# A change to a kernel

A Trainium2 kernel in Tile. Each change is traced through the code before it is run; then its result is given, and at the end why.

## The inputs

From the reference program:

~~~python
D_MODEL = 1024
BATCH = 1
SEQ = 512
DEPTH = 2
POOL_GROUPS = 4
POOL_WINDOWS = (2, 4, 8, 16)
POOL_WIDTH = 3 * D_MODEL // 8
POOL_GROUP_DIM = POOL_WIDTH // POOL_GROUPS
CONV_WIDTH = 3 * D_MODEL // 8
HEAD_DIM = 64
DIL_CONFIGS = ((128, 1), (512, 4), (2048, 16))
HEADS_PER_GROUP = 4
ATTN_HEADS = HEADS_PER_GROUP * len(DIL_CONFIGS)
ATTN_WIDTH = ATTN_HEADS * HEAD_DIM
ATTN_OUT_WIDTH = HEADS_PER_GROUP * HEAD_DIM
ROT_DIM = HEAD_DIM // 4
ROPE_THETA = 500000.0
QUERY_BLOCK = 128
N_BRANCHES = 3
IN_SPLITS = (POOL_WIDTH, CONV_WIDTH, CONV_WIDTH, CONV_WIDTH, ATTN_WIDTH, ATTN_WIDTH, ATTN_WIDTH, N_BRANCHES * D_MODEL)
IN_WIDTH = POOL_WIDTH + 3 * CONV_WIDTH + 3 * ATTN_WIDTH + N_BRANCHES * D_MODEL
MEM_LEN = 256
MEM_HEADS = 4
MEM_HEAD_DIM = D_MODEL // 8
MEM_WIDTH = MEM_HEADS * MEM_HEAD_DIM
D_FF = ((8 * D_MODEL // 3 + 127) // 128) * 128
CONV_K = 3
RMS_EPS = 1e-6
GRID_W = 64
CTX_LEN = 256
ROPE_THETA_2 = 10000.0
NORM_EPS = 1e-6
NEG_INF = -1e30
C_V = 64
def setup_inputs(seed=0):
    out = dict(first_inputs(seed))
    for name, value in second_inputs(seed + 1).items():
        if name != "x":
            out[name + "_2"] = value
    return out
def setup_inputs(seed=0):
    import zlib
    import numpy as np
    out = dict(_drawn_inputs(seed))
    spreads = {}
    factors = {'ada_b_2': 5.683,
     'norm_g_2': 3.206,
     'ab_sink_2': 64.0,
     'diff_lambda_2': 8.0,
     'diff_subln_g_2': 8.0,
     'mla_q_norm_g_2': 8.0,
     'mla_kv_norm_g_2': 7.593}
    for name, (base, spread) in spreads.items():
        noise = np.random.default_rng([zlib.crc32(name.encode()), seed]).standard_normal(out[name].shape)
        drawn = base * np.exp(spread * noise) if base else spread * noise
        out[name] = jnp.asarray(drawn.astype(out[name].dtype))
    for name, factor in factors.items():
        out[name] = (out[name] * factor).astype(out[name].dtype)
    return out
~~~

## The kernel

This version passes the check below. Parts that the changes do not touch are left out, as marked.

~~~python
import math
from contextlib import ExitStack
import numpy as np
import concourse.bass as bass
import concourse.tile as tile
from concourse import mybir
from concourse.masks import make_identity
from concourse._compat import with_exitstack
F32 = mybir.dt.float32
R = mybir.dt.float32r
BF = mybir.dt.bfloat16
I32 = mybir.dt.int32
# ... lines 13 to 16 left out
P = 128
S = 512
D = 1024
KC = D // P
DEPTH = 2
NF = 22
# ... lines 23 to 50 left out
    for _ in gen:
        pass
class Net:
    def __init__(self, tc, ctx, I, out):
        self.tc, self.nc, self.I, self.out = tc, tc.nc, I, out
# ... lines 56 to 58 left out
        self.ident = self.const.tile([P, P], F32, name="ident")
# ... lines 60 to 64 left out
    def pool(self, ctx, name, bufs=1, **kw):
        return ctx.enter_context(self.tc.tile_pool(name=name, bufs=bufs, reuse_waits="tile", **kw))
# ... lines 67 to 71 left out
        self.psum_pools(self.ringctx, ps=4)
    def psum(self, tag="ps"):
        pool, n = self.banks[tag]
        return pool.tile([P, 2, 512] if tag in ("ps", "S") else [P, 512], F32, name=tag, bufs=n)
    def copy(self, out, in_, scale=1.0):
        return self.nc.scalar.activation(out, in_, AF.Copy, scale=scale)
    def sub(self, out, a, b):
        return self.nc.vector.tensor_tensor(out, a, b, op=ALU.subtract)
    def split(self, hi, lo, src):
        self.copy(hi, src)
        self.sub(lo, src, f32(hi))
    def split_scaled(self, hi, lo, src, s):
        self.copy(hi, src, scale=s)
        self.nc.vector.scalar_tensor_tensor(lo, src, s, f32(hi), op0=ALU.mult, op1=ALU.subtract)
    def wload(self, src, pool=None):
        n = src.shape[1]
        pool = pool or self.wp
        raw = self.rawp.tile([P, 1024], F32, name="raw")
        hi = pool.tile([P, 1024], R, name="whi")
        lo = pool.tile([P, 1024], R, name="wlo")
        self.nc.sync.dma_start(raw[:, :n], src)
        self.split(hi[:, :n], lo[:, :n], raw[:, :n])
        return hi, lo
    def mm3(self, ps, l, r, first, last):
        mm = self.nc.tensor.matmul
        mm(ps, lhsT=l[0], rhs=r[0], start=first, stop=False)
        mm(ps, lhsT=l[0], rhs=r[1], start=False, stop=False)
        mm(ps, lhsT=l[1], rhs=r[0], start=False, stop=last)
# ... lines 100 to 120 left out
        ps = self.psum("ps" if "ps" in self.banks else "S")
        for kc in range(KC):
# ... lines 123 to 127 left out
    def prenorm(self, x, g, hT, t, shift=None, quick=False):
        h = self.big.tile([P, D], F32, name="big")
        r = self.rstd(x, junk=h.bitcast(BF))
        self.nc.vector.scalar_tensor_tensor(h, x, r, g, op0=ALU.mult, op1=ALU.mult)
        if shift is not None:
            (self.nc.vector if quick else self.nc.gpsimd).tensor_tensor(h, h, shift, op=ALU.add)
        self.to_T(h, hT, t)
    def postnorm(self, x, y, g, psum=False, last=False):
        stt = self.nc.vector.scalar_tensor_tensor
        r = self.rstd(y)
        yg = self.yg.tile([P, D], F32, name="yg")
        if psum and not last:
            stt(yg, y, r, g, op0=ALU.mult, op1=ALU.mult)
            self.nc.gpsimd.tensor_tensor(x, x, yg, op=ALU.add)
            return
        (self.nc.vector if last else self.nc.gpsimd).tensor_tensor(yg, y, g, op=ALU.mult)
        stt(x, yg, r, x, op0=ALU.mult, op1=ALU.add)
    def new_hT(self):
        return (self.hp.tile([P, KC, S], R, name="hThi"), self.hp.tile([P, KC, S], R, name="hTlo"))
    def new_hC(self):
        return (self.hcp.tile([P, KC, 256], R, name="hChi"), self.hcp.tile([P, KC, 256], R, name="hClo"))
    def lead1(self, name, l):
# ... lines 150 to 175 stand in the diff
            self.mm3(ps, (unit[0][:, c : c + w], unit[1][:, c : c + w]), (hT[0][:, kc, :n], hT[1][:, kc, :n]),
                     first and i == 0, last and i == len(kcs) - 1)
    def out_part(self, acts, wsrc, tiles, yps, first, last, epi):
        units = [self.wload(w) for w in wsrc]
# ... lines 180 to 188 left out
    def out_tiles(self, acts, units, tiles, epi):
        for t in tiles:
            ps = self.psum()
            for i, (a, u) in enumerate(zip(acts, units)):
                for hf in range(2):
                    c = slice(hf * 512, hf * 512 + 512)
                    self.mm3(ps[:, hf], self.at(a, t), (u[0][:, c], u[1][:, c]), i == 0, i == len(acts) - 1)
            epi(t, ps.rearrange("p a b -> p (a b)"))
# ... lines 197 to 202 left out
    def spill_x(self, write=True):
        d = self.xd.rearrange("(t p) d -> t p d", p=P)
        for t in range(4):
            if write:
                self.nc.sync.dma_start(d[t], self.x[t])
        self.xctx.close()
        return d if write else self.I["x"].rearrange("(j b) d -> b j d", b=4)
    def open_xc(self):
        self.xcctx = ExitStack()
        pool = self.pool(self.xcctx, "xc", side="right")
        self.xc = [pool.tile([P, D], F32, name=f"xc{t}") for t in range(2)]
# ... lines 214 to 216 left out
        nc, I = self.nc, self.I
# ... lines 218 to 251 left out
    def consts1(self):
        nc, I, c = self.nc, self.I, self.c1
        self.mask0 = c.tile([P, 7 * P], BF, name="mask0")
        self.mask12 = c.tile([P, 2 * P], BF, name="mask12")
        with self.tc.tile_pool(name="masktmp", bufs=1) as tp:
            m = tp.tile([P, 9 * P], F32, name="m")
            nc.sync.dma_start(m, I["mask1"])
            nc.vector.tensor_copy(self.mask0, m[:, : 7 * P])
            nc.vector.tensor_copy(self.mask12, m[:, 7 * P :])
        self.poolc = c.tile([P, 3, 2, 17], F32, name="poolc")
        nc.sync.dma_start(self.poolc, I["poolc"])
# ... lines 263 to 268 stand in the diff
            for kc in range(nk):
                w, k = ws[kc // 2], kc % 2
                self.mm3(ps, (hi[:, kc], lo[:, kc]),
                         (w[0][:, k * n : k * n + n], w[1][:, k * n : k * n + n]), kc == 0, kc == nk - 1)
                yield 1.27 * n
            evac(t, ps)
    def pipeline(self, items, fill, ns):
        for i in range(len(items) + 3):
            for d in (0, 2, 1, 3):
                if 0 <= i - d < len(items) and items[i - d][d] is not None:
                    items[i - d][d]()
            fill.run(ns)
    def ptile(self):
        self.turn = (self.turn + 1) % 3
        return self.yg.tile([P, D], F32, name="yg") if self.turn == 2 else self.big.tile([P, D], F32, name="big")
# ... lines 284 to 304 left out
        PT = self.ptp.tile([P, 6, P], F32, name="PT")[:, :nk]
# ... lines 306 to 318 left out
        nk = PTs[0].shape[1]
# ... lines 320 to 323 left out
        nc, W = self.nc, self.I["w_qkv"]
        tt = nc.vector.tensor_tensor
        for w, name in enumerate("qk"):
            tok = self.work.tile([P, 4, 384], F32, name="tok")
# ... lines 328 to 351 left out
    def items1(self, p, g, fill, oT):
        mm = self.nc.tensor.matmul
        sh = {}
        out = []
        def item(b, h):
# ... lines 357 to 373 left out
                st["P"], r = self.exps(st["s"], st["nm"], 768)
                self.norm_probs(st["P"], r)
            def tr():
                sh[b, h] = self.probs_T(st["P"], 6)
            def pv():
# ... lines 379 to 385 left out
                if b == 3:
                    self.copy(oT, sh["o"])
            return (qk, soft, tr, pv if h else None)
        return [item(b, h) for b in range(4) for h in range(2)]
    def shifts(self, dst, src, k):
        if k in (1, 2):
            return [(dst[:, k:4, :], src[:, 0 : 4 - k, :]), (dst[:, 0:k, 1:], src[:, 4 - k : 4, : P - 1])]
        j = k // 4
        return [(dst[:, :, j:], src[:, :, : P - j])]
    def conv3(self, c, u, w):
        nc = self.nc
        nc.scalar.activation(c, u, AF.Identity, scale=w[:, 2:3])
        for k in (1, 2):
            for d, s in self.shifts(c, u, k):
                nc.vector.scalar_tensor_tensor(d, s, w[:, 2 - k : 3 - k], d, op0=ALU.mult, op1=ALU.add)
    def conv_branch(self, l, hT, bT):
        nc, I = self.nc, self.I
        cw = self.work.tile([P, 3, 3], F32, name="cw")
        nc.sync.dma_start(cw, I["conv_b_w"][l])
        four = lambda ap: ap.rearrange("p (b j) -> p b j", b=4)
        for c in range(3):
            ts = []
            for i in range(3):
                ps = self.psum("p")
                yield from self.projT_steps(ps, self.wload(I["w_conv"][l, 3 * c + i]), hT)
                if i < 2:
                    t = self.t2.tile([P, 512], F32, name="t2")
                if i == 0:
                    self.copy(t, ps)
                    u = t
                elif i == 1:
                    nc.vector.tensor_tensor(u, u, ps, op=ALU.mult)
                    self.conv3(four(t), four(u), cw[:, c])
                    cv = t
                else:
                    nc.vector.tensor_tensor(bT[c], cv, ps, op=ALU.mult)
    def pool_in(self, l, hT, pooled):
        nc, I = self.nc, self.I
        for c in range(3):
            ps = self.psum("p")
            yield from self.projT_steps(ps, self.wload(I["w_pool"][l, c]), hT)
            new = lambda: self.t2.tile([P, 4, P], F32, name="t2")
            u = new()
            self.copy(u, ps.rearrange("p (b j) -> p b j", b=4))
            cur, keep = u, []
            for i, k in enumerate((1, 2, 4, 8)[: c + 2]):
                nxt = new()
                nc.gpsimd.tensor_copy(nxt, cur)
                for (d, s), (d0, _) in zip(self.shifts(nxt, cur, k), self.shifts(cur, cur, k)):
                    nc.gpsimd.tensor_tensor(d, d0, s, op=ALU.add)
                cur = nxt
                keep.append(nxt)
            t = new()
            pc = self.poolc[:, c]
            for i, s in enumerate(keep[-2:]):
                nc.vector.tensor_tensor(s[:, :, 0:4], s[:, :, 0:4], pc[:, i, 1:17].rearrange("p (b j) -> p b j", b=4), op=ALU.mult)
            nc.vector.scalar_tensor_tensor(t, keep[-2], pc[:, 0, 0:1], u, op0=ALU.mult, op1=ALU.subtract)
# ... lines 443 to 447 left out
        nc, I = self.nc, self.I
# ... lines 449 to 459 left out
    def projT_steps(self, ps, unit, hT):
        for kc in range(KC):
            c = slice(kc * P, (kc + 1) * P)
            self.mm3(ps, (unit[0][:, c], unit[1][:, c]), (hT[0][:, kc], hT[1][:, kc]), kc == 0, kc == KC - 1)
            yield 648
    def mix1(self, l, hT, lead):
        nc, I = self.nc, self.I
        with ExitStack() as ctx:
            cf = ExitStack()
            with ExitStack() as c2:
# ... lines 470 to 490 stand in the diff
                fill.add("pool", self.pool_out(l, pooled, aF))
                self.pipeline(self.items1(0, gs[0], fill, oF[0]) + self.items1(1, gs[1], fill, oF[1]), fill, 5800)
                fill.drain()
            self.open_ring()
            mp = self.pool(ctx, "mT", KC)
            with ExitStack() as c2:
# ... lines 497 to 502 left out
                aT, bT, oT = ([parts(f) for f in F] for F in (aF, bF, oF))
                cf.close()
                self.open_x(back)
                mT = []
                for d in range(KC):
# ... lines 508 to 512 left out
                        th = self.t2.tile([P, 512], F32, name="t2")
# ... lines 514 to 518 left out
                        n = self.t2.tile([P, 512], F32, name="t2")
# ... lines 520 to 523 left out
                    t = mp.tile([P, 2, 512], R, name="mT")
                    self.split_scaled(t[:, 0], t[:, 1], m, 0.5)
                    mT.append((t[:, 0], t[:, 1]))
            self.mem_tiles(l)
# ... lines 528 to 534 stand in the diff
        mp = self.pool(self.mctx, "mem", side="right")
        g = self.gain(self.I["norm_memkv"][l])
        self.mT = (mp.tile([P, KC, 256], R, name="mThi"), mp.tile([P, KC, 256], R, name="mTlo"))
        for t in range(2):
            m = self.yg.tile([P, D], F32, name="yg")
            self.nc.sync.dma_start(m, self.I["mem"][t * P : (t + 1) * P])
            self.prenorm(m, g, self.mT, t)
    def out_full(self, ctx, acts, W, tiles, epi):
        wo = self.pool(ctx, "wo", 3)
        Wo = W.rearrange("(k p) d -> k p d", p=P)
        self.out_tiles(acts, [self.wload(Wo[k], wo if k > 4 else None) for k in range(KC)], tiles, epi)
    def mem1(self, l, hT, lead):
        nc, I = self.nc, self.I
        with ExitStack() as ctx:
# ... lines 549 to 552 left out
            mT = self.mT
# ... lines 554 to 559 left out
            for u in range(4):
                w = self.wload(I["w_mv"][l, u])
                for k in range(2):
                    kc = 2 * u + k
                    for t in range(2):
# ... lines 565 to 570 stand in the diff
            pp = self.pool(ctx, "P", 2)
            units = [self.wload(I["w_mq"][l, h]) for h in range(4)]
            qT = [u4.tile([P, 2, 512], R, name="u4") for _ in range(4)]
            oT = [u4.tile([P, 2, 512], R, name="u4") for _ in range(4)]
            def queries(half):
                cs = slice(half * 256, half * 256 + 256)
# ... lines 577 to 581 left out
            def attend(half):
                Ps = []
                for t in (2 * half, 2 * half + 1):
                    q = slice(t * P, (t + 1) * P)
# ... lines 586 to 588 left out
                        self.mm3(sv[:, h], (qT[h][:, 0, q], qT[h][:, 1, q]), (kT[:, h, 0], kT[:, h, 1]), True, True)
                    Pt = pp.tile([P, 4, 256], F32, name="P")
                    self.softmax(Pt, sv, 4)
                    Ps.append(Pt)
                return Ps
            def values(half, Ps):
                cs = slice(half * 256, half * 256 + 256)
                PT = (mp.tile([P, 8, 256], R, name="PThi"), mp.tile([P, 8, 256], R, name="PTlo"))
                for i, Pt in enumerate(Ps):
                    pt = self.psum()
                    for k in range(8):
                        nc.tensor.transpose(pt[:, k // 4, (k % 4) * P : (k % 4 + 1) * P], Pt[:, k // 2, (k % 2) * P : (k % 2 + 1) * P], self.ident)
                    qh = slice(i * P, (i + 1) * P)
                    self.split(PT[0][:, :, qh], PT[1][:, :, qh], pt.rearrange("p a (k q) -> p (a k) q", q=P))
                for h in range(0, 4, 2):
                    ps = self.psum()
                    for i in range(2):
                        v = slice((h + i) * P, (h + i + 1) * P)
                        for k in range(2):
                            self.mm3(ps[:, i, :256], (V[0][:, k, v], V[1][:, k, v]), (PT[0][:, 2 * (h + i) + k], PT[1][:, 2 * (h + i) + k]), k == 0, k == 1)
                        self.split(oT[h + i][:, 0, cs], oT[h + i][:, 1, cs], ps[:, i, :256])
            queries(0)
            Ps = attend(0)
            queries(1)
            values(0, Ps)
            Ps = attend(1)
            g = self.gain(I["norm_mem_post"][l])
            hT, pre = lead()
# ... lines 617 to 623 stand in the diff
        return hT
    def softmax(self, Pt, sv, group, nsink=None):
        nc = self.nc
        nm = self.sm.tile([P, 4], F32, name="nm4")[:, :group]
        nc.vector.tensor_reduce(nm, sv, axis=AX.X, op=ALU.min)
        if nsink is not None:
# ... lines 630 to 633 left out
        if nsink is not None:
# ... lines 635 to 637 left out
            nc.vector.tensor_tensor(den, den, es, op=ALU.add)
# ... lines 639 to 649 stand in the diff
        with ExitStack() as ctx:
            cp = self.pool(ctx, "cw")
            self.t2 = self.pool(ctx, "t2", 5)
# ... lines 653 to 655 left out
            cw = cp.tile([P, NF, 3], F32, name="cw")
            nc.sync.dma_start(cw, I["conv_ffn_w"][l])
            g = self.gain(I["norm_ffn_post"][l])
            yps = {}
            Wd = I["w_down"][l].rearrange("(k p) d -> k p d", p=P)
            xs = self.x
            if last_layer:
                self.reorder()
            fill = Fill()
            fill.add("ada", self.ada_rows(l, ap))
            f0 = 0
            early = {}
            for n in (4, 4, 4, 3, 3, 4):
                acts = []
                for f in range(f0, f0 + n):
# ... lines 671 to 677 stand in the diff
                        ps = self.psum()
                        for i in range(2):
                            self.projT(ps[:, i], self.wload(I["w_up"][l, i * NF + f]), hT, range(KC), col=P)
                    c = self.t2.tile([P, 4, P], F32, name="t2")
                    self.conv3(c, ps[:, 0].rearrange("p (b j) -> p b j", b=4), cw[:, f])
                    cf = c.rearrange("p b j -> p (b j)")
                    nc.scalar.activation(cf, cf, AF.Silu)
                    a = self.t2.tile([P, 512], F32, name="t2")
# ... lines 686 to 692 left out
                    else:
                        self.split(t[:, 0], t[:, 1], a)
                    acts.append((t[:, 0], t[:, 1]))
                    if f > 1:
                        fill.run(3)
                epi = None
# ... lines 699 to 705 stand in the diff
    def reorder(self):
        nc = self.nc
        d = self.dram.tile([S, D], F32, name="xd")
        for b in range(4):
            nc.sync.dma_start(d[b * P : (b + 1) * P], self.x[b])
        for t in range(4):
            for b in range(4):
                nc.sync.dma_start(self.x[t][32 * b : 32 * b + 32], d[b * P + 32 * t : b * P + 32 * t + 32])
    def ada_setup(self):
        nc, I = self.nc, self.I
        raw = self.const.tile([P, KC, 2], F32, name="craw")
        nc.sync.dma_start(raw[:, :, 0], I["c_2"].rearrange("o (k p) -> p (o k)", p=P))
        nc.sync.dma_start(raw[:, :, 1], I["c_ctx_2"].rearrange("(k p) -> p k", p=P))
        self.cs = self.const.tile([P, KC, 2], F32, name="cs")
        nc.scalar.activation(self.cs, raw, AF.Silu)
        self.ones = self.const.tile([P, 32], F32, name="ones")
        nc.gpsimd.memset(self.ones, 1.0)
        self.ada = [self.dram.tile([2, 6, D], F32, name=f"ada{l}") for l in range(DEPTH)]
    def ada_rows(self, l, pool):
        nc, I = self.nc, self.I
        for i in range(6):
# ... lines 727 to 745 left out
            for q in range(4):
                r, h = q // 2, q % 2
                rows, cols = slice(32 * q, 32 * q + 32), slice(h * 512, h * 512 + 512)
# ... lines 749 to 751 left out
                nc.tensor.matmul(ps[rows], lhsT=self.ones, rhs=acc[r][:, cols], start=True, stop=True, tile_position=(0, 32 * q))
            nc.vector.tensor_tensor(bias, bias, ps, op=ALU.add)
            if gi is not None:
                nc.vector.scalar_tensor_tensor(bias, bias, 1.0 if i in (1, 4) else 0.0, ng, op0=ALU.add, op1=ALU.mult)
            for q in range(4):
# ... lines 757 to 768 stand in the diff
        with self.tc.tile_pool(name="masktmp", bufs=1) as tp:
# ... lines 770 to 808 left out
    def transposed(self, tok, col, tiles, dst, scale, w=P, tag="p"):
        tiles = list(tiles)
# ... lines 811 to 819 left out
    def proj_ab(self, hT, i, g, tags, tiles=(0, 1, 2, 3, 4, 5)):
        tok = self.work.tile([P, 6, 256], F32, name="tok")
        v = self.work.tile([P, 6, P], F32, name="v", bufs=3)
        def evac(t, ps):
            self.copy(tok[:, t], ps[:, 0:256])
            self.nc.vector.tensor_copy(v[:, t], ps[:, 256:384])
            if t < 4:
                for u, nh in ((tok, 4), (v, 2))[: 2 if i == 4 else 1]:
                    self.rope2(u[:, t].rearrange("p (h d) -> p h d", d=64), self.tabs["cos_ab"][:, t], self.tabs["sin_ab"][:, t], nh, 64)
# ... lines 829 to 831 left out
        for n, src, col, s in lst:
# ... lines 833 to 839 left out
        sh = {}
# ... lines 841 to 871 left out
            def tr():
                sh["T", t] = self.probs_T(sh[t][0][0], 6)
# ... lines 874 to 889 left out
            def tr():
                sh["T", t] = self.probs_T(sh[t][0][0], 2)
            return (qk, soft, tr, lambda: finish(t, 2))
        return [item(t, m, t == 0 and m == 0) for t in range(4) for m in range(2)] + [ctx_item(t) for t in (4, 5)]
    def window_items(self, g4, g5, fill, oT):
        nc = self.nc
        mm = nc.tensor.matmul
        sh = {}
# ... lines 898 to 924 left out
                st["P"], r = self.exps(st["s"], st["nm"], nk * P, sink)
                self.norm_probs(st["P"], r)
            def tr():
                sh[t, c, kv] = self.probs_T(st["P"], nk)
# ... lines 929 to 940 left out
        def ctx_item(t, half, kv):
# ... lines 942 to 952 left out
                st["P"] = self.ptile()[:, :512]
                i = 4 * kv + 2 * half
                self.softmax(st["P"].rearrange("p (c k) -> p c k", c=2), st["s"], 2, nsink=self.nsink[:, i : i + 2])
            def tr():
                sh[t, half, kv] = self.probs_T(st["P"], 4).rearrange("p (c k) q -> p k c q", k=2)
# ... lines 958 to 966 left out
            return (qk, soft, tr, pv if kv else None)
        return [item(t, c, kv) for t in range(4) for c in range(4) for kv in range(2)] + [ctx_item(t, half, kv) for t in (4, 5) for half in range(2) for kv in range(2)]
    def mix_ab(self, hT, lead):
        nc, I = self.nc, self.I
        with ExitStack() as ctx:
# ... lines 972 to 994 stand in the diff
                for h in range(4):
                    items += self.diff_items(h, gs[h], fill, oB[h])
                self.pipeline(items, fill, 2900)
                fill.drain()
                oT = self.new_hT() + self.new_hC()
                self.pipeline(self.window_items(gs[4], gs[5], fill, oT), fill, 0)
                for t in range(6):
                    ps = self.psum("p")
                    for h in range(4):
                        nc.tensor.transpose(ps[:, h * P : (h + 1) * P], oB[h][:, t], self.ident)
                    hi, lo = self.at(oT, t)
                    self.split(hi[:, 4:8], lo[:, 4:8], ps.rearrange("p (h q) -> p h q", h=4))
# ... lines 1007 to 1023 stand in the diff
        nt = len(xs)
        tiles = (4, 5, 0, 1, 2, 3)[6 - nt :]
        with ExitStack() as ctx:
# ... lines 1027 to 1029 left out
            gx = gc = None
            yps = {}
            Wd = I["ffn_w2_2"][l].rearrange("(k p) d -> k p d", p=P)
            W = I["ffn_w13_2"]
            f0 = 0
            early, earlyc = {}, {}
            hc = hT[2:]
            for n in parts:
                acts = []
                for f in range(f0, f0 + n):
                    if f == 0:
                        load = [[self.wload(W[l, i * NF + k]) for i in range(2)] for k in range(2)]
                        if nt > 4:
                            for k in range(2):
                                earlyc[k] = self.psum()[:, 0].rearrange("p (i n) -> p i n", i=2)
# ... lines 1045 to 1051 stand in the diff
                    else:
                        ps = self.psum()
                        pc = self.psum()[:, 0].rearrange("p (i n) -> p i n", i=2) if nt > 4 else None
                        for i in range(2):
                            u = self.wload(W[l, i * NF + f])
# ... lines 1057 to 1065 left out
                    a = ap.tile([P, 2, nt * P], R, name="a")
                    self.split(a[:, 0], a[:, 1], s)
                    acts.append((a[:, 0], a[:, 1]))
                epi = None
                if f0 + n == NF:
# ... lines 1071 to 1077 stand in the diff
    def mla_latents(self, hT, lat, kTs):
        nc, I = self.nc, self.I
# ... lines 1080 to 1082 left out
        gk = work.tile([P, 256], F32, name="gk")
        nc.sync.dma_start(gk, I["mla_kv_norm_g_2"].rearrange("e d -> (e d)").partition_broadcast(P))
        qlT = (lat.tile([P, 3, 512], R, name="qlhi"), lat.tile([P, 3, 512], R, name="qllo"))
        klT = (lat.tile([P, 2, 768], R, name="klhi"), lat.tile([P, 2, 768], R, name="kllo"))
        krs = work.tile([P, 6, 96], F32, name="krs")
        nc.gpsimd.memset(krs, 0.0)
        def norm_T(src, n, g, dst, t):
            r = self.rstd(src, n)
            tok = work.tile([P, 384], F32, name="lat", bufs=2)[:, :n]
            nc.vector.scalar_tensor_tensor(tok, src, r, g, op0=ALU.mult, op1=ALU.mult)
            ps = self.psum()[:, 0]
            for c in range(n // P):
                nc.tensor.transpose(ps[:, c * P : (c + 1) * P], tok[:, c * P : (c + 1) * P], self.ident)
            q = slice(t * P, (t + 1) * P)
            self.split(dst[0][:, :, q], dst[1][:, :, q], ps[:, :n].rearrange("p (c q) -> p c q", c=n // P))
        def kv_evac(t, ps):
            nc.vector.tensor_copy(krs[:, t, 64:96], ps[:, 256:288])
            if t < 4:
                self.rope2(krs[:, t : t + 1, 64:96], self.tabs["cos_c"][:, t], self.tabs["sin_c"][:, t], 1, 32)
            norm_T(ps[:, :256], 256, gk, klT, t)
        drain(self.tok_proj(hT, I["mla_w_kv_2"], (4, 5, 0, 1, 2, 3), 288, kv_evac, tags=("ps",)))
        drain(self.tok_proj(hT, I["mla_w_q_2"], range(4), 384, lambda t, ps: norm_T(ps, 384, gq, qlT, t), tags=("ps",)))
        ps = self.psum().rearrange("p a b -> p (a b)")
        for t in range(6):
            nc.tensor.transpose(ps[:96, t * P : (t + 1) * P], krs[:, t], self.ident)
        for j in range(2):
            self.split(kTs[j][0][64:96, 0], kTs[j][1][64:96, 0], ps[64:96, :768])
# ... lines 1110 to 1112 left out
    def proj_mla(self, grp, pr, qlT, klT, kT, g, tags):
        nc, I = self.nc, self.I
        if pr == 0:
            tok = g["tok"] = self.work.tile([P, 4, 384], F32, name="tok")
            def evac(t, ps):
                self.copy(tok[:, t], ps)
                self.rope2(tok[:, t].rearrange("p (h d) -> p h d", d=96)[:, :, 64:96], self.tabs["cos_c"][:, t], self.tabs["sin_c"][:, t], 4, 32)
# ... lines 1120 to 1145 left out
    def mla_items(self, grp, pr, kT, g, fill, after, oT):
        sh = {}
        def item(t, h):
# ... lines 1149 to 1163 left out
                st["P"], r = self.exps(st["s"], st["nm"], 768)
                self.norm_probs(st["P"], r)
            def tr():
                sh[t, h] = self.probs_T(st["P"], 6)
            def pv():
# ... lines 1169 to 1173 left out
                if t == 3:
                    self.split(oT[0][:, 2 * grp + pr], oT[1][:, 2 * grp + pr], sh["o"])
            return (qk, soft, tr, pv if h else None)
        return [item(t, h) for t in range(4) for h in range(2)]
    def mix_mla(self, hT, lead):
        nc, I = self.nc, self.I
# ... lines 1180 to 1192 stand in the diff
                    self.psum_pools(c3, S=2, T=2, o=1, p=1)
                    self.work = self.pool(c3, "attn")
                    self.ptp = self.pool(c3, "PT", 3)
                    fill = Fill()
                    gs = [{} for _ in range(4)]
                    keys = [(grp, pr) for grp in range(4) for pr in range(2)]
                    proj = [self.proj_mla(grp, pr, qlT, klT, kTs[pr], gs[grp], ("p",) if grp + pr else ("p", "T", "T")) for grp, pr in keys]
                    drain(proj[0])
                    after = list(zip(keys, proj))[1:] + [None]
                    items = []
                    for (grp, pr), nxt in zip(keys, after):
                        items += self.mla_items(grp, pr, kTs[pr], gs[grp], fill, nxt, oT)
                    self.pipeline(items, fill, 1100)
                    fill.drain()
            self.open_x(back)
            self.open_ring()
            return self.b2_out(ctx, 1, oT, I["mla_w_out_2"][0], self.x, lead)
    def run(self, ctx, stop=None):
# ... lines 1211 to 1213 left out
        self.gp = self.pool(ctx, "gain", 3)
        self.turn = 0
        self.big = self.pool(ctx, "big", 2)
        self.yg = self.pool(ctx, "yg", 1)
        self.jk = self.pool(ctx, "junk")
# ... lines 1219 to 1231 stand in the diff
                    "mem": lambda: self.lead1("norm_ffn_pre", l),
                    "ffn": lambda: self.lead1("norm_mix_pre", l + 1) if l + 1 < DEPTH else self.lead2(0, 0, c=False),
                }
# ... lines 1235 to 1254 stand in the diff
    def dump2(self):
        self.ringctx.close()
# ... lines 1257 to 1289 left out
    col = lambda l, i: w_in[l][:, edges[i] : edges[i + 1]]
    def qkv(l):
        ps = []
# ... lines 1293 to 1357 left out
    tok = 4 * np.arange(4)[None, :] + np.arange(4)[:, None]
# ... lines 1359 to 1368 left out
    I = {k: nc.dram_tensor(f"in_{k}_dram", a.shape, mybir.dt.from_np(a.dtype), kind="ExternalInput").ap() for k, a in arrays.items()}
# ... lines 1370 to 1380 left out
~~~

## The check

Each version is built for the chip and then run in the instruction-level simulator with its race detector on. The run must end, and the outputs must be finite and agree with the reference within bounds. A version can fail by a data race, a semaphore race, a deadlock, NaN or inf, wrong values, a read of memory that it has not written, or a refusal by the build. The simulator fills memory that was never written with NaN and refuses most reads of bytes that still belong to an earlier tile. Tile gives a tile its slot at its first write; tiles of one tag take their slots in the order in which the code first writes them, while other ready work may be reordered; a deadlock over slots is found when the kernel is built.

## Change 1, to the kernel above

~~~diff
--- before.py
+++ after.py
@@ -150,26 +150,27 @@
         g = self.gain(self.I[name][l])
         hT = self.new_hT()
         return hT, lambda t: self.prenorm(self.x[t], g, hT, t)
-    def lead2(self, l, i, c=True):
+    def lead2(self, l, i, c=True, gp=None):
         hT = self.new_hT() + (self.new_hC() if c else ())
         rows = {}
         def pre(t):
             row = int(t > 3)
             if row not in rows:
-                rows[row] = self.mod_row(l, row, i + 1), self.mod_row(l, row, i)
+                rows[row] = [self.mod_row(l, row, i + k, gp if row else None) for k in (1, 0)]
             g, shift = rows[row]
             self.prenorm(self.x[t] if t < 4 else self.xc[t - 4], g, hT, t, shift, quick=t == 3)
         return hT, pre
-    def ending(self, post, pre, tiles):
-        done = []
+    def ending(self, post, pre, lag=1):
         def epi(t, y):
-            if pre and done:
-                pre(done[-1])
+            if len(self.late) > lag:
+                self.late.pop(0)[1]()
             post(t, y)
-            done.append(t)
-            if pre and len(done) == len(tiles):
-                pre(t)
+            if pre:
+                self.late.append((t, lambda: pre(t)))
         return epi
+    def ready(self, t):
+        while any(u == t for u, _ in self.late):
+            self.late.pop(0)[1]()
     def projT(self, ps, unit, hT, kcs, col=0, n=S, w=P, off=0, first=True, last=True):
         for i, kc in enumerate(kcs):
             c = off + i * col
@@ -263,6 +264,7 @@
     def tok_proj(self, hT, wsrc, tiles, n, evac, nk=KC, tags=("p",)):
         ws = [self.wload(wsrc[u]) for u in range((nk + 1) // 2)]
         for i, t in enumerate(tiles):
+            self.ready(t)
             tag = tags[i % len(tags)]
             ps = (self.psum()[:, 0] if tag == "ps" else self.psum(tag))[:, :n]
             hi, lo = self.at(hT, t)
@@ -470,21 +472,24 @@
                 if l > 0:
                     self.ringctx.close()
                 self.psum_pools(c2, S=2, T=2, o=1, p=1)
-                if hT is None:
+                if l == 0:
                     hT, pre = self.lead1("norm_mix_pre", l)
                     for t in range(4):
                         pre(t)
-                back = self.spill_x(l > 0)
-                fp = self.pool(cf, "brf", 8, side="right")
+                    self.rope1()
+                    self.consts1()
+                    self.ada_setup()
                 self.t2 = self.pool(c2, "t2", 6)
                 self.work = self.pool(c2, "attn")
                 self.qk = self.pool(c2, "qk", 6)
                 self.ptp = self.pool(c2, "PT", 4)
-                oF, aF, bF = ([fp.tile([P, 512], F32, name="brf") for _ in range(n)] for n in (2, 3, 3))
                 fill = Fill()
                 gs = [{}, {}]
                 pooled = []
                 drain(self.proj1(l, 0, hT, gs[0], ("p", "T", "T")))
+                back = self.spill_x(l > 0)
+                fp = self.pool(cf, "brf", 8, side="right")
+                oF, aF, bF = ([fp.tile([P, 512], F32, name="brf") for _ in range(n)] for n in (2, 3, 3))
                 fill.add(1, self.proj1(l, 1, hT, gs[1], ("p",)))
                 fill.add("pool", self.pool_in(l, hT, pooled))
                 fill.add("conv", self.conv_branch(l, hT, bF))
@@ -528,7 +533,7 @@
             g = self.gain(I["norm_mix_post"][l])
             hT, pre = lead()
             post = lambda t, y: self.postnorm(self.x[t], y, g, psum=True, last=t == 3)
-            self.out_full(ctx, mT, I["w_out"][l], range(4), self.ending(post, pre, range(4)))
+            self.out_full(ctx, mT, I["w_out"][l], range(4), self.ending(post, pre))
         return hT
     def mem_tiles(self, l):
         self.mctx = ExitStack()
@@ -565,6 +570,7 @@
                         hi, lo = self.at(mT, t)
                         self.mm3(ps[:, t], (hi[:, kc], lo[:, kc]), (w[0][:, k * 512 : k * 512 + 512], w[1][:, k * 512 : k * 512 + 512]),
                                  kc == 0, kc == KC - 1)
+            self.ready(3)
             self.split(V[0], V[1], ps)
             self.mctx.close()
             mp = self.pool(ctx, "PT")
@@ -617,7 +623,7 @@
             Wo = I["w_mo"][l].rearrange("(k p) d -> k p d", p=P)
             units = [self.wload(Wo[k]) for k in range(4)]
             acts = [(o[:, 0], o[:, 1]) for o in oT]
-            epi = self.ending(lambda t, y: self.postnorm(self.x[t], y, g, psum=True, last=t == 3), pre, range(4))
+            epi = self.ending(lambda t, y: self.postnorm(self.x[t], y, g, psum=True, last=t == 3), pre)
             self.out_tiles(acts, units, (0, 1), epi)
             values(1, Ps)
             self.out_tiles(acts, units, (2, 3), epi)
@@ -639,11 +645,13 @@
         nc.vector.reciprocal(den, den)
         for h in range(group):
             self.norm_probs(Pt[:, h], den[:, h : h + 1])
-    def up_lead(self, nlead, load, pss, hT, cols, extra=None):
-        for cs in cols:
-            for f in range(nlead):
+    def up_lead(self, load, pss, hT):
+        for half in range(2):
+            cs = slice(half * 256, half * 256 + 256)
+            for f in range(2):
+                self.ready(2 * half + f)
                 for i in range(2):
-                    self.projT(pss[f][:, i, cs], load[f][i], (hT[0][:, :, cs], hT[1][:, :, cs]), range(KC), col=P, n=cs.stop - cs.start)
+                    self.projT(pss[f][:, i, cs], load[f][i], (hT[0][:, :, cs], hT[1][:, :, cs]), range(KC), col=P, n=256)
     def ffn1(self, l, hT, lead):
         nc, I = self.nc, self.I
         last_layer = l == DEPTH - 1
@@ -671,7 +679,7 @@
                     if f == 0:
                         load = [[self.wload(I["w_up"][l, i * NF + k]) for i in range(2)] for k in range(2)]
                         early = {k: self.psum() for k in range(2)}
-                        self.up_lead(2, load, early, hT, (slice(0, 256), slice(256, 512)))
+                        self.up_lead(load, early, hT)
                     if f in early:
                         ps = early[f]
                     else:
@@ -699,7 +707,7 @@
                 if f0 + n == NF:
                     fill.drain()
                     hT, pre = lead()
-                    epi = self.ending(lambda t, y: self.postnorm(xs[t], y, g, last=t == 3), pre, range(4))
+                    epi = self.ending(lambda t, y: self.postnorm(xs[t], y, g, last=t == 3), pre)
                 self.out_part(acts, [Wd[f] for f in range(f0, f0 + n)], range(4), yps, f0 == 0, f0 + n == NF, epi)
                 f0 += n
         return hT
@@ -757,12 +765,10 @@
                 r, h = q // 2, q % 2
                 nc.sync.dma_start(self.ada[l][r : r + 1, i, h * 512 : h * 512 + 512], bias[32 * q : 32 * q + 1])
             yield 1
-    def mod_row(self, l, row, i):
-        t = self.gp.tile([P, D], F32, name="g")
+    def mod_row(self, l, row, i, pool=None):
+        t = (pool or self.gp).tile([P, D], F32, name="g")
         self.nc.sync.dma_start(t, self.ada[l][row, i].partition_broadcast(P))
         return t
-    def mod_gain(self, l, row, i):
-        return self.mod_row(l, row, i + 1), self.mod_row(l, row, i)
     def consts2(self, c):
         nc, I = self.nc, self.I
         self.mask2 = c.tile([P, 2 * P], BF, name="mask2")
@@ -972,23 +978,27 @@
             with ExitStack() as c2:
                 self.ringctx.close()
                 self.psum_pools(c2, S=2, T=2, o=1, p=1)
-                back = self.spill_x()
                 self.open_xc()
                 hT = hT + self.new_hC()
-                g, sh = self.mod_row(0, 1, 1), self.mod_row(0, 1, 0)
-                for t in (4, 5):
-                    self.prenorm(self.xc[t - 4], g, hT, t, sh)
-                self.xcctx.close()
+                rows = []
+                def pre(t):
+                    if not rows:
+                        rows.extend((self.mod_row(0, 1, 1), self.mod_row(0, 1, 0)))
+                    self.prenorm(self.xc[t - 4], rows[0], hT, t, rows[1])
+                self.late += [(4, lambda: pre(4)), (5, lambda: pre(5))]
                 cp = self.pool(c2, "const2")
                 self.consts2(cp)
                 self.tables(cp, ("cos_ab", "sin_ab"), 64)
                 self.work = self.pool(c2, "attn")
                 self.qk = self.pool(c2, "qk", 5)
-                self.ptp = self.pool(c2, "PT", 4)
-                oB = [cp.tile([P, 6, P], F32, name=f"oB{h}") for h in range(4)]
                 fill = Fill()
                 gs = [{} for _ in range(6)]
                 drain(self.proj_ab(hT, 0, gs[0], ("p", "T", "T")))
+                self.xcctx.close()
+                back = self.spill_x()
+                self.ptp = self.pool(c2, "PT", 4)
+                oBp = self.pool(c2, "oB")
+                oB = [oBp.tile([P, 6, P], F32, name=f"oB{h}") for h in range(4)]
                 for i in range(1, 6):
                     fill.add(i, self.proj_ab(hT, i, gs[i], ("p",)))
                 items = []
@@ -1007,17 +1017,16 @@
             self.open_x(back)
             self.open_xc()
             self.open_ring()
-            self.gp, gp = self.pool(ctx, "gains", 6), self.gp
             hT = self.b2_out(ctx, 0, oT, I["ab_w_out_2"], self.x + self.xc, lead)
-            self.gp = gp
         return hT
     def b2_out(self, ctx, l, oT, W, xs, lead):
         tiles = (4, 5, 0, 1, 2, 3)[6 - len(xs) :]
-        gc = self.mod_row(l, 1, 2) if len(xs) > 4 else None
-        gx = self.mod_row(l, 0, 2)
-        hT, pre = lead()
+        gp = self.pool(ctx, "gains", 4 if len(xs) > 4 else 1)
+        gc = self.mod_row(l, 1, 2, gp) if len(xs) > 4 else None
+        gx = self.mod_row(l, 0, 2, gp)
+        hT, pre = lead(gp)
         post = lambda t, y: self.postnorm(xs[t], y, gx if t < 4 else gc, psum=True, last=t == 3)
-        self.out_full(ctx, [[o[:, k] for o in oT] for k in range(KC)], W, tiles, self.ending(post, pre, tiles))
+        self.out_full(ctx, [[o[:, k] for o in oT] for k in range(KC)], W, tiles, self.ending(post, pre, 2 if len(tiles) > 4 else 1))
         return hT
     def ffn2(self, l, hT, xs, parts, nact, lead):
         nc, I = self.nc, self.I
@@ -1045,7 +1054,7 @@
                                 for i in range(2):
                                     self.projT(earlyc[k][:, i], load[k][i], hc, range(KC), col=P, n=256)
                         early = {k: self.psum() for k in range(2)}
-                        self.up_lead(2, load, early, hT, (slice(0, 256), slice(256, 512)))
+                        self.up_lead(load, early, hT)
                     if f in early:
                         ps = early[f]
                         pc = earlyc.get(f)
@@ -1071,7 +1080,7 @@
                     gc = self.mod_row(l, 1, 5) if nt > 4 else None
                     gx = self.mod_row(l, 0, 5)
                     hT, pre = lead() if lead else (None, None)
-                    epi = self.ending(lambda t, y: self.postnorm(xs[t], y, gx if t < 4 else gc, last=t == 3), pre, tiles)
+                    epi = self.ending(lambda t, y: self.postnorm(xs[t], y, gx if t < 4 else gc, last=t == 3), pre, 2 if nt > 4 else 1)
                 self.out_part(acts, [Wd[f] for f in range(f0, f0 + n)], tiles, yps, f0 == 0, f0 + n == NF, epi)
                 f0 += n
         return hT
@@ -1180,13 +1189,13 @@
         with ExitStack() as ctx:
             with ExitStack() as c2:
                 self.xcctx.close()
-                back = self.spill_x()
                 lat = self.pool(c2, "lat")
                 self.tables(lat, ("cos_c", "sin_c"), 32)
                 kTs = [(lat.tile([P, 2, 768], R, name=f"kThi{i}"), lat.tile([P, 2, 768], R, name=f"kTlo{i}")) for i in range(2)]
                 with ExitStack() as c3:
                     self.work = self.pool(c3, "latw")
                     qlT, klT = self.mla_latents(hT, lat, kTs)
+                back = self.spill_x()
                 oT = self.new_hT()
                 self.ringctx.close()
                 with ExitStack() as c3:
@@ -1219,13 +1228,11 @@
         self.dram = ctx.enter_context(tc.tile_pool(name="dram", bufs=1, space=bass.MemoryType.DRAM))
         self.xd = self.dram.tile([S, D], F32, name="xd")
         self.open_x(self.I["x"].rearrange("(j b) d -> b j d", b=4))
-        self.ada_setup()
+        self.late = []
         self.hp = self.pool(ctx, "hT")
         hT = None
         with ExitStack() as c:
             self.c1 = self.pool(c, "const1")
-            self.rope1()
-            self.consts1()
             for l in range(DEPTH):
                 leads = {
                     "mix": lambda: self.lead1("norm_mem_pre", l),
@@ -1235,20 +1242,25 @@
                 for n, lead in leads.items():
                     hT = getattr(self, n + "1")(l, hT, lead)
                     if stop == f"{n}{l}":
+                        for _, pre in self.late:
+                            pre()
                         if n == "mix":
                             self.mctx.close()
                         return self.dump1() if (n, l) != ("ffn", 1) else self.dump2()
         self.hcp = self.pool(ctx, "hC")
-        hT = self.mix_ab(hT, lambda: self.lead2(0, 3))
+        hT = self.mix_ab(hT, lambda gp: self.lead2(0, 3, gp=gp))
         if stop == "b2mix0":
+            self.ready(3)
             self.xcctx.close()
             return self.dump2()
         hT = self.ffn2(0, hT, self.x + self.xc, (3, 3, 3, 3, 3, 3, 4), 4, lambda: self.lead2(1, 0))
         if stop == "b2ffn0":
+            self.ready(3)
             self.xcctx.close()
             return self.dump2()
-        hT = self.mix_mla(hT, lambda: self.lead2(1, 3, c=False))
+        hT = self.mix_mla(hT, lambda gp: self.lead2(1, 3, c=False))
         if stop == "b2mix1":
+            self.ready(3)
             return self.dump2()
         self.ffn2(1, hT, self.x, (4, 4, 4, 3, 3, 4), 6, None)
         self.dump2()
~~~

### Trace

1. Inventory, in the order of the diff.
- `lead2`: the two modulation rows come from one list; row 1 may come from pool `gp`.
- `ending`: prenorms go into `self.late`, popped with a lag; `ready(t)` pops until tile t is done.
- `tok_proj`: `self.ready(t)` before each tile.
- `mix1`: l == 0 setup (`rope1`, `consts1`, `ada_setup`) moves in; `spill_x` and pool `brf` move behind the first projection.
- `mem1`: `self.ready(3)` before V is split.
- `up_lead`: loops over half and f with `self.ready(2 * half + f)`.
- `mix1`, `mem1`, `ffn1`, `ffn2`, `b2_out`: new calls of `ending`, and in `ffn1` and `ffn2` of `up_lead`.
- `mod_row` takes a pool; `mod_gain` goes.
- `mix_ab`: context prenorms deferred, `spill_x` later, oB in its own pool.
- `mix_mla`: `spill_x` later.
- `run`: `self.late = []`, flushing at stops, leads taking `gp`.

2. The queue by hand, lag 1, tiles 0 to 3. At t=0 the length is 0, post runs, (0) is appended. At t=1 `len(self.late) > lag` is 1 > 1, false; the queue becomes [0, 1]. At t=2 tile 0 is popped and prenormed; [1, 2]. At t=3 tile 1 is popped; [2, 3]. Two prenorms therefore outlive the phase. Does `lambda: pre(t)` bind a wrong t? Each `epi` call has its own t, so no.

3. Lag 2 with tiles 4, 5, 0, 1, 2, 3. Pops happen at t=1 (4), t=2 (5) and t=3 (0). What remains is [1, 2, 3]. Context tiles 4 and 5 are done before the `earlyc` projections read `hc`.

4. `mix1`, l = 0. The queue is empty and all four `pre(t)` run directly. `to_T` picks `"ps" if "ps" in self.banks else "S"`, and S exists from `psum_pools(c2, S=2, T=2, o=1, p=1)`. The tables are made before `drain(self.proj1(...))`, which is their first use among the printed lines. `rope1` itself is mostly left out, so its temporaries are not judged. `self.ada` is first needed in `ffn1`, later.

5. Space in `mix1`: x is 4 tiles of 4096 bytes, 16384 bytes; brf is 8 of 2048, also 16384. x now sits beside t2, attn, qk and PT where brf sat before, so the peak there does not grow. `spill_x` closes x before `fp` opens, so the right side keeps stack order.

6. `mix1` to `mem1`. [2, 3] is pending. kT and V are built from `mT`, the memory tiles, not from hT. `self.ready(3)` pops 2, then 3, since the loop continues while any u equals 3. `queries(0)` reads hT only afterwards. The V accumulator holds one of four `ps` slots while `to_T` takes another; nothing in the printed lines holds all four. This handoff closes.

7. Gain slots, `gp` with 3. `mem1` takes its post gain and the `lead1` gain; `ffn1` takes its `norm_ffn_post` gain as the third. The pending `lead1` gain keeps its slot until tiles 2 and 3 are prenormed. No slot cycle follows.

8. `mem1` to `ffn1`, l = 0. The calls `out_tiles(acts, units, (0, 1), epi)` and then `(2, 3)` share one epi, so step 2 applies: on entry to `ffn1` the queue is [2, 3]. The hT here is the new pair from `lead1`; tiles 0 and 1 have been written and 2 and 3 have not.

9. `up_lead` by hand. half=0, f=0: `ready(0)` finds no 0; `cs` is 0:256, tiles 0 and 1, both written. half=0, f=1: `ready(1)` finds nothing; same columns. half=1, f=0: `self.ready(2 * half + f)` is `ready(2)`, which pops (2); the queue is [3], no u equals 2, so it stops. Then `projT` reads `hT[0][:, :, cs]` and `hT[1][:, :, cs]` with cs 256:512. half=1, f=1: `ready(3)` pops tile 3, after those two projections were already traced.

10. Are columns 384:512 really tile 3's? The body of `to_T` is left out. `attend(half)` takes t in (2*half, 2*half+1) with `q = slice(t * P, (t + 1) * P)`, from queries of columns half*256 to half*256+256, and conv views the columns as `(b j)` with b=4. Tile 3 is 384:512. Even an interleaved layout would put some tile 3 columns into an earlier read.

11. Can anything else run `pre(3)` before that read? The only pops are in `ending`, `ready` and the stop flush in `run`. No `tok_proj` lies between the end of `mem1` and `up_lead`, and `ada_rows` contains no printed call of `ready`; every `ready` call is an added line and so is in the diff. Does Tile's scheduling repair it? Dependencies follow trace order: the later write of tile 3 becomes a write after the read, so it is held behind the matmuls.

12. What do the matmuls read? hT is a new tile of pool `hT` with one buffer per tag. Its slot was taken at `pre(0)`, over the hT that `mem1` used. Columns 384:512 of the new tile have no write yet, so those bytes still belong to the earlier tile. The read is of f=0's gate and up projections, for all 8 kc, hi and lo.

13. Remaining places. `ffn2` with [1, 2, 3]: half=0, f=0 calls `ready(0)`, which pops nothing, and reads 0:256 with tile 1 missing: the same fault, later. `mix_ab`: the queue becomes [2, 3, 4, 5] and `tok_proj` readies each tile before its own read; `xcctx.close()` follows the drain. The two context rows come after the older gains and their readers in code order. `mix_mla`: latents start at tile 4, and the queue after `ffn2` is again [1, 2, 3], with 4 and 5 done. `spill_x` follows them, so x stays open for the late prenorms.

14. Weighing. The first handoff, mix to mem, is sound. The second, mem to ffn in layer 0, reads columns 384:512 of hT before anything writes them, on every schedule. The numbers would be wrong too, but the read itself is met first and the simulator refuses it. No build refusal, slot cycle or race met earlier appears in the printed lines. The forecast is a failed read of unwritten or foreign bytes in `up_lead` of the first `ffn1`.

Verdict before the run: it reads memory that it has not written, or goes out of bounds (chance of passing: 3 in 100).

### Result

The version read memory that it had not written, or went out of bounds.

~~~text
RuntimeError: Attempt to read data for sbuf tensor hThi_4474 (id: 568) accessed memory that's potentially conflicting with
  - hThi_3476 (line 146, 
~~~

## Trying a fix

Steps 9 and 12 found it: `hThi_4474`, the new hT, is read over `hThi_3476`, whose line 146 entry is cut. Both tiles of a half must precede its reads. The same deferral slips in `ffn1`: `reorder()` permutes `self.x` before the last layer's pending prenorms 2 and 3.

~~~diff
--- before.py
+++ after.py
@@ -649,6 +649,6 @@
         for half in range(2):
             cs = slice(half * 256, half * 256 + 256)
+            self.ready(2 * half + 1)
             for f in range(2):
-                self.ready(2 * half + f)
                 for i in range(2):
                     self.projT(pss[f][:, i, cs], load[f][i], (hT[0][:, :, cs], hT[1][:, :, cs]), range(KC), col=P, n=256)
@@ -668,6 +668,4 @@
             Wd = I["w_down"][l].rearrange("(k p) d -> k p d", p=P)
             xs = self.x
-            if last_layer:
-                self.reorder()
             fill = Fill()
             fill.add("ada", self.ada_rows(l, ap))
@@ -681,4 +679,6 @@
                         early = {k: self.psum() for k in range(2)}
                         self.up_lead(load, early, hT)
+                        if last_layer:
+                            self.reorder()
                     if f in early:
                         ps = early[f]
~~~

`ready(1)` and `ready(3)` now empty the queue through each half before its first projection, and `reorder` follows all four prenorms. The main risk is in the first `ffn2`: two `earlyc` and two `early` tiles fill the four `ps` slots before prenorms 2 and 3 need one. The failing version built with that same pressure, likely because the context readers can run early. Other left-out uses of x remain a smaller risk. Chance of passing: 80 in 100.

The patched version passed the check.

The pass confirms that the three hunks together close the refused read, and the check found no further fault. The move of `ready` and the move of `reorder` were not run apart, so the need for the second rests on the code; the patched version was not run on a chip. Deferral past each phase stays. Tile 2's and tile 3's prenorms now both precede f=0 of half 1, which reads both. That the context readers run early remains a guess at left-out lines.

## Why change 1 failed

A slice may be read only after the last tile that it spans is written, and `cs` spans two tiles for each f. The old `ending` gave this for free: at `len(done) == len(tiles)` it ran the last prenorm, so nothing was pending at `up_lead` or `reorder`. By the code, a chip would be harmed: the matmuls would multiply stale activations.

The trace in hindsight. The forecast was right. Step 9 decided it, and step 12 gave the form of the failure, an older hT in the same slot, which the message bears out.

Step 11 is false in "The only pops are in `ending`, `ready` and the stop flush": the flush runs `for _, pre in self.late: pre()` and pops nothing. Its conclusion stands.

The later `ffn2` fault of step 13 follows from the code but was not run by itself; the patched version does not have it, because `ready(1)` comes before half 0's projections. The trace missed that `reorder` ran ahead of the pending prenorms. Step 10 rested on the left-out `to_T`, and step 4 left `rope1` open; the patched version passed with `rope1` where the change put it.

To carry over. When per-tile work is deferred into a queue, list for every reader the full range of tiles its slice spans, and check that the last of them is flushed before the first read. Check as well that nothing rewrites the deferred work's own source, as `reorder` does to `self.x`.
